# A change to a kernel

A Trainium2 kernel in raw Bass. Each change is traced through the code before it is run; then its result is given, and at the end why.

## The inputs

From the reference program:

~~~python
D_MODEL = 1024
BATCH = 1
SEQ = 512
DEPTH = 2
CTX_LEN = 256
GRID_W = 64
EPS = 1e-6
D_CONV = 512
CONV_WIDTH = 31
GLA_HEADS = 4
GLA_DK = 64
GLA_DV = 128
GLA_QK = GLA_HEADS * GLA_DK
GLA_V = GLA_HEADS * GLA_DV
GLA_RANK = 16
GLA_GATE_NORM = 16.0
GLA_CHUNK = 64
ATT_HEADS = 8
ATT_KV_HEADS = 2
ATT_GROUP = ATT_HEADS // ATT_KV_HEADS
ATT_HD = 64
ATT_Q = ATT_HEADS * ATT_HD
ATT_KV = ATT_KV_HEADS * ATT_HD
ATT_BLOCK = 128
ROPE_AXIS_DIM = ATT_HD // 2
ROPE_THETA = 10000.0
IN_SPLITS = (D_CONV, D_CONV, D_CONV,
             GLA_QK, GLA_QK, GLA_V, GLA_V, GLA_RANK, GLA_RANK,
             ATT_Q, ATT_KV, ATT_KV, ATT_Q,
             D_MODEL, D_MODEL, D_MODEL)
N_IN = sum(IN_SPLITS)
D_INNER = 2 * D_MODEL
D_MLSTM = D_INNER // 2
D_RET = D_INNER - D_MLSTM
N_HEADS_MLSTM = 4
N_HEADS_RET = 4
HD_M = D_MLSTM // N_HEADS_MLSTM
HD_R = D_RET // N_HEADS_RET
CONV_K = 4
CHUNK = 64
ROPE_BASE = 10000.0
D_IN_PROJ = 5 * D_MLSTM + 2 * N_HEADS_MLSTM + 4 * D_RET
def setup_inputs(seed=0):
    out = dict(first_inputs(seed))
    for name, value in second_inputs(seed + 1).items():
        if name != "x":
            out[name + "_2"] = value
    return out
def setup_inputs(seed=0):
    import zlib
    import numpy as np
    out = dict(_drawn_inputs(seed))
    spreads = {}
    factors = {'c_ctx': 2.73,
     'norm_g': 8.0,
     'b_mod': 6.256,
     'b_in': 8.0,
     'conv_dw_b': 8.0,
     'conv_ln_g': 8.0,
     'conv_ln_b': 8.0,
     'gla_b_gate': 7.698,
     'gla_norm_g': 8.0,
     'q_norm_g': 8.0,
     'k_norm_g': 8.0,
     'norm_g_2': 6.852,
     'conv_b_2': 190.577,
     'b_igate_2': 64.0,
     'gn_m_2': 60.093,
     'gn_r_2': 38.239,
     'final_g_2': 22.253}
    for name, (base, spread) in spreads.items():
        noise = np.random.default_rng([zlib.crc32(name.encode()), seed]).standard_normal(out[name].shape)
        drawn = base * np.exp(spread * noise) if base else spread * noise
        out[name] = jnp.asarray(drawn.astype(out[name].dtype))
    for name, factor in factors.items():
        out[name] = (out[name] * factor).astype(out[name].dtype)
    return out
~~~

## The kernel

This version passes the check below. Parts that the changes do not touch are left out, as marked.

~~~python
from contextlib import ExitStack
from itertools import chain
import numpy as np
import concourse.bass as bass
from concourse import mybir
F32 = mybir.dt.float32
I32 = mybir.dt.int32
ALU = mybir.AluOpType
ACT = mybir.ActivationFunctionType
AX = mybir.AxisListType
P = 128
D = 1024
KD = D // P
TC, TX = 256, 512
T = TC + TX
DEPTH = 2
EPS = 1e-6
HALF_PI = float(np.pi / 2)
C_VAL, C_GLU, C_CGATE, C_GQ, C_GK, C_GV, C_GG, C_LR, C_AQ, C_AK, C_AV, C_AG, C_M = (
    0, 512, 1024, 1536, 1792, 2048, 2560, 3072, 3104, 3616, 3744, 3872, 4384)
TAPS, PAD = 31, 15
GLA_CHUNK = 64
RANK = 16
C_MI, C_RQ = 5120, 5128
HEADS2, HD2, TAPS2 = 4, 256, 4
CH = 128
# ... lines 27 to 33 stand in the diff
    i = np.arange(P)
    c[:, K_ID:K_ID + P] = np.eye(P)
    c[:, K_HALF:K_HALF + P] = (i[:, None] // 64 == i[None] // 64) / 64.0
# ... lines 37 to 61 left out
    rope = np.stack([np.cos(ang), np.sin(ang)], 1).astype(np.float32)
    return c, m, rope
def mod_groups(l, a):
    todo = ([(0, g) for g in range(8, 12)] if l == 0 else []) + [(l + 1, g) for g in range(12)]
    n = len(todo) // 4
# ... lines 67 to 81 stand in the diff
            yield [("values", n, c)]
        yield [("turn", n, NCH - 1)]
# ... lines 84 to 95 left out
class Counts:
    def __init__(self, nc, ctx, known):
        self.nc, self.ctx, self.known, self.at, self.sems = nc, ctx, known, {}, {}
    def sem(self, name):
        if name not in self.sems:
            self.sems[name] = self.ctx.enter_context(self.nc.semaphore(name))
        return self.sems[name]
    def mark(self, key, name, count):
        assert key not in self.at, key
        self.at[key] = (name, count)
    def reached(self, key):
        if self.known is None:
            return self.sem("draft"), 1
        name, count = self.known[key]
        return self.sem(name), count
class Lane:
    def __init__(self, counts, eng, who):
        self.m, self.eng, self.who, self.name, self.n = counts, eng, who, None, {}
    def stage(self, name):
        self.name = f"{self.who}_{name}"
        self.n.setdefault(self.name, 0)
    def tell(self, key=None):
        self.n[self.name] += 1
        if key is not None:
            self.m.mark(key, self.name, self.n[self.name])
        return self.m.sem(self.name), 1
    def link(self, ins, key=None):
        ins.then_inc(*self.tell(key))
        self.eng.wait_ge(self.m.sem(self.name), self.n[self.name])
def write_program(nc, I, out, known):
    with ExitStack() as ctx:
        def sb(name, shape, dt=F32):
            return ctx.enter_context(nc.sbuf_tensor(name, shape, dt))
        m = Counts(nc, ctx, known)
        at = m.reached
        const = sb("const", [P, K_END])
        xT = sb("xT", [P, KD, T])
        hT = sb("hT", [P, KD, T])
        RING, SLOT = 4, 2048
        wring = sb("wring", [P, RING, SLOT])
        NSET = 7
        FIRST_SETS, LATER_SETS = [6, 0], [1, 2, 3, 4, 5]
        cols = sb("cols", [P, NSET, P])
        cT = sb("cT", [P, 24])
        modT = sb("modT", [P, 2, 24, 2])
        posi = sb("posi", [P, TX], I32)
        gsT = sb("gsT", [P, KD, 2])
        rstd = sb("rstd", [P, T])
        rope = sb("rope", [P, 2, TX])
# ... lines 145 to 147 left out
        arena = sb("arena", [P, A0 + A1 + A2])
        def cut(at, *shape):
            n = int(np.prod(shape))
            v = arena[:, at:at + n]
            if len(shape) == 2:
                v = v.rearrange("p (a b) -> p a b", b=shape[1])
            elif len(shape) == 3:
                v = v.rearrange("p (a b c) -> p a b c", b=shape[1], c=shape[2])
            return v, at + n
        res, _ = cut(0, 12, T)
# ... lines 158 to 174 left out
        gscan = sb("gscan", [P, T])
# ... lines 176 to 184 left out
        UO = {"c": 0, "x": TC + 2 * PAD}
        cg, _ = cut(A0 + A1, 4, T)
# ... lines 187 to 190 left out
        md, o = cut(A0 + 20 * T, 2, 512)
        assert o <= A0 + A1 + A2, o
        md_first, _ = cut(A0 + 15 * T, 2, 512)
        xin, _ = cut(A0, 6, D)
# ... lines 195 to 206 stand in the diff
        NM, o = cut(o, 260)
        HN, o = cut(o, 256)
        KW, o = cut(o, 256)
        C2, o = cut(o, 2, 260)
        UBs, o = cut(o, TX)
        rI, o = cut(o, TX)
        rF, o = cut(o, TX)
        rM, o = cut(o, TX)
# ... lines 215 to 228 stand in the diff
        ones = const[:, K_ONE:K_ONE + P]
        block = ctx.enter_context(nc.Block())
# ... lines 231 to 236 stand in the diff
        def set1(l):
            return [(I["norm_g"][l], 0, 8), (I["b_mod"][l], 8, 24),
# ... lines 239 to 253 left out
        def col(s, r):
            return cols[:, s, r:r + 1]
        @block.tensor
        def _(eng):
# ... lines 258 to 260 left out
            def claim(*banks):
                for b in banks:
                    if b in last_on:
                        eng.wait_ge(*at(("free", last_on.pop(b))))
            def next_bank(ring, key):
                turn_of[ring] += 1
                b = rings[0][ring][turn_of[ring] % len(rings[0][ring])]
                if b in last_on:
                    eng.wait_ge(*at(("free", last_on[b])))
# ... lines 270 to 272 left out
            def job(ring, key, mms):
                mms(bank[next_bank(ring, key)]).then_inc(*pe.tell(("full", key)))
            def weights(view, K, C, parts=None):
                n = len(plan)
                slot = wring[:, n % RING, 0:K * C].rearrange("p (k c) -> p k c", c=C)
# ... lines 278 to 281 left out
            def used(key):
                plan[-1][1] = key
            def wv(t, c0, C):
                return t[:, c0:c0 + C].rearrange("(k p) c -> p k c", p=P)
            def acc(parts):
                def mms(out):
                    for i, (o_, a, b_) in enumerate(parts):
                        last = eng.matmul(o_(out), a, b_, start=(i == 0), stop=(i == len(parts) - 1))
                    return last
                return mms
            def project(key, w, c, src, K, sg, ring="A", M=P):
                t0, n = SEG[sg]
                job(ring, key, acc([(lambda o_: o_[0:M, 0:n], w[:, k, c:c + M], src[:, k, t0:t0 + n])
                                    for k in range(K)]))
# ... lines 296 to 333 left out
            eng.wait_ge(*at("first rows in"))
# ... lines 335 to 357 left out
            def mod_finish(L, g):
                ncol = 2 if L < 2 else 1
                eng.wait_ge(*at(("mod summed", L, g)))
                i = mod_no[0] % 2
                mod_no[0] += 1
# ... lines 363 to 369 stand in the diff
            mod_no = [0]
            def square_sum(L, k):
                for i, sg in enumerate(["x", "c"] if L < 2 else ["x"]):
                    t0, n = SEG[sg]
                    eng.wait_ge(*at(("squares", L, sg, k)))
                    mm = eng.matmul(bank[4 + i][:, 0:n], ones, hT[:, k, t0:t0 + n], start=(k == 0), stop=(k == KD - 1))
                    mm.then_inc(*pe.tell(("ss", L, sg, k)))
            def gla_core(l, p, d, between, rate):
# ... lines 378 to 392 left out
                if d == 0 and (l, p) != (0, 0):
                    eng.wait_ge(*at(("gla out read", l if p else l - 1, 1 - p)))
# ... lines 395 to 403 left out
                for ui, u in enumerate(order):
# ... lines 405 to 408 left out
                    if outs:
                        eng.wait_ge(*at(("att masked", key, u)))
                        eng.wait_ge(*at(("gla v", l)))
                        for hh in range(2):
                            h = 2 * p + hh
                            c1 = col0 + (hh * 256 if sg == "c" else 0)
                            first = d == 0 and ((sg == "x" and u == 2) or (sg == "c" and u == 0 and hh == 0))
                            last = eng.matmul(accs[sg][hh][:, c1:c1 + P], gv[:, u, h * P:(h + 1) * P],
                                              AM[:, ui % 2, hh * P:(hh + 1) * P], start=first, stop=False,
                                              skip_group_check=True)
# ... lines 419 to 689 left out
            for l in range(DEPTH):
# ... lines 691 to 699 left out
                def gate_cols():
# ... lines 701 to 706 left out
                    eng.wait_ge(*at(("gate rows", l)))
                    job("A", ("gcols", l), mms)
                    def mms2(o_):
                        for h in range(4):
                            last = eng.matmul(o_[:, h * NCH:(h + 1) * NCH], const[0:4, K_SEL + h * P:K_SEL + (h + 1) * P],
                                              rI[0:4, P - 1:TX:P], start=True, stop=True)
                        return last
# ... lines 714 to 719 stand in the diff
                    q, v = qk2[b], vv[b]
                    if kind == "mod load":
                        if l < DEPTH - 1:
# ... lines 723 to 726 left out
                    elif kind == "out":
# ... lines 728 to 733 left out
                        eng.wait_ge(*at(("ys", l, 6)))
                        for k in range(14):
                            eng.matmul(bank[7 - j][:, 0:TX], w_out[j][:, k, :], ys[:, k, :], start=(k == 0), stop=False)
                    elif kind == "gates":
# ... lines 738 to 754 stand in the diff
                                                                     rU[0:4, :], start=True, stop=True))
                    else:
                        c = x[0]
                        k = (l, n, c)
                        ts = slice(c * P, (c + 1) * P)
                        W = HD2 if r else HD2 + 1
                        if kind == "scores":
                            eng.wait_ge(*at(("qk ready", l, n)))
                            job("V", ("s2", k), acc([(lambda o_: o_[:, 0:P], q[:, 2 + j, ts], q[:, j, ts]) for j in range(2)]))
                            if c < NCH - 1:
                                def mms(o_):
                                    for j in range(2):
                                        last = eng.transpose(o_[:, j * P:(j + 1) * P], q[:, 2 + j, ts], ident)
                                    return last
                                eng.wait_ge(*at(("qk ready", l, n)))
# ... lines 770 to 776 stand in the diff
                                job("V", ("inter", k), acc([(lambda o_: o_[:, 0:W], q[:, j, ts], C2[:, j, 0:W])
                                                            for j in range(2)]))
# ... lines 779 to 785 stand in the diff
                            def mms3(o_):
                                for j in range(2):
# ... lines 788 to 792 left out
                for j in range(OUT_EARLY):
                    key = ("y", L, j, "x")
                    eng.wait_ge(*at(("ys", l, 7)))
                    for k in range(14, 16):
                        mm = eng.matmul(bank[7 - j][:, 0:TX], w_out[j][:, k, :], ys[:, k, :], start=False, stop=(k == 15))
                    mm.then_inc(*pe.tell(("full", key)))
# ... lines 799 to 814 left out
            for u in range(4):
                for half in range(2):
# ... lines 817 to 821 left out
                    eng.wait_ge(*at(("h ready", 4, "x", KD - 1)))
                    job("A", ("final", u, half), mms)
        @block.scalar
        def _(eng):
            act = Lane(m, eng, "act")
            act.stage("start")
            def fn(out_, in_, func, key=None, **kw):
# ... lines 829 to 835 stand in the diff
                    evac(("xT", k, g), xT[:, k, t0:t0 + n], 0, n)
            evac(("cols", 6), cols[:, 6, :], 0, P)
            fn(cT[:, :], cols[:, 6, 8:32], ACT.Silu, ("cT",))
# ... lines 839 to 860 left out
            def tiles(name, l, dst, ntile, seg, func=ACT.Identity, b0=None, off=None, first=0):
                for j in range(first, first + ntile):
                    for sg in seg:
                        t0, n = SEG[sg]
                        t1 = off[sg] + PAD if off else t0
                        kw = {"bias": col(l, b0 + j)} if b0 is not None else {}
# ... lines 867 to 948 left out
            for l in range(DEPTH):
# ... lines 950 to 1059 left out
                for a in range(4):
                    mods = mod_groups(l, a)
# ... lines 1062 to 1078 left out
                            modulate(mods[2 + b_][0], [mods[2 + b_][1]])
                            act.stage("merge")
            act.stage("rotary")
# ... lines 1082 to 1088 stand in the diff
                head_of_layer(L)
                act.stage("cell_gates")
# ... lines 1091 to 1097 left out
                def silu(n, j):
                    eng.wait_ge(*at(("conv2", l, n, j)))
                    q = qk2[n % 2]
                    last = j == 3
                    cb = col(s, 96 + (8 if j >= 2 else 0) + 2 * (n % 4) + j % 2)
                    fn(q[:, j, :], q[:, j, :], ACT.Silu, ("qk ready", l, n) if last else None, bias=cb)
                for kind, n, *x in steps2():
# ... lines 1105 to 1109 left out
                    elif kind == "gates":
                        evac(("gcols", l), qcol[:, :, :, :], 0, 64)
                        fn(qcol[:, :, 0, :], qcol[:, :, 0, :], ACT.Exp)
# ... lines 1113 to 1144 stand in the diff
                    elif kind == "scores":
                        c = x[0]
                        k = (l, n, c)
                        if c < NCH - 1:
# ... lines 1149 to 1151 left out
                            elif n:
                                eng.wait_ge(*at(("full", ("dC", (l, n - 1, NCH - 2), 1))))
                            if not r:
                                eng.wait_ge(*at(("gate cols scaled", l)))
                            evac(("kT", k), KW, 0, HD2, ACT.Copy, scale=scale)
                            m.mark(("kw", k), *m.at[("free", ("kT", k))])
                    elif kind == "values":
                        c = x[0]
                        k = (l, n, c)
                        if c or n:
                            eng.wait_ge(*at(("hn", (l, n, c - 1) if c else (l, n - 1, NCH - 1))))
# ... lines 1163 to 1172 left out
        def _(eng):
            dve = Lane(m, eng, "dve")
            dve.stage("start")
            tt = lambda o_, a, b, op, key=None: dve.link(eng.tensor_tensor(o_, a, b, op), key)
            ts = lambda o_, a, s1, s2, op0, op1, key=None: dve.link(
# ... lines 1178 to 1182 left out
            M_, A_, S_ = ALU.mult, ALU.add, ALU.subtract
# ... lines 1184 to 1190 left out
            def modulate(L, g):
                i = len(mods_done) % 2
                slot, count = mod_slot[L, g]
                w = wring[:, slot, :].rearrange("p (k c) -> p k c", c=256)
                eng.wait_ge(m.sem(f"w_slot{slot}"), count)
                if len(mods_done) > 1:
# ... lines 1197 to 1203 stand in the diff
                            ("mod summed", L, g) if (c, k) == (ncol - 1, KD - 1) else None)
                mods_done.append((L, g))
            def norm(L):
# ... lines 1207 to 1209 left out
                if L < 4:
                    eng.wait_ge(*at(("free", (("mod", L), 7, 1))))
# ... lines 1212 to 1224 left out
            def gate_first(l, p, d):
# ... lines 1226 to 1229 left out
                eng.wait_ge(*at("gscan in"))
# ... lines 1231 to 1332 left out
            for l in range(DEPTH):
# ... lines 1334 to 1418 left out
                for a in range(4):
# ... lines 1420 to 1424 left out
                    for b_ in range(3):
                        eng.wait_ge(*at(("free", ("mout", l, a, b_, 1, last))))
# ... lines 1427 to 1430 left out
                eng.wait_ge(*at(("free", (("mod", l), 11, 1))))
# ... lines 1432 to 1443 left out
            PI = float(np.nextafter(np.float32(np.pi), np.float32(0)))
            cp(WT, posi[:, :])
            ts(WT, WT, const[:, K_FREQ:K_FREQ + 1], None, M_, None)
            ts(UBs, WT, float(1 / (2 * np.pi)), 12582912.0, M_, A_)
            ts(UBs, UBs, -12582912.0, None, A_, None)
# ... lines 1449 to 1458 stand in the diff
                dve.link(eng.memset(vv[b][:, :, HD2:HD2 + 1], 1.0))
            dve.link(eng.memset(small[0:4, 32:33], 0.0))
            dve.link(eng.memset(pre[:, :, 0:TAPS2 - 1], 0.0), ("pre zero", 0))
            for l in range(DEPTH):
# ... lines 1463 to 1468 stand in the diff
                eng.wait_ge(*at(("f ln", l)))
                eng.wait_ge(*at(("free", ("if", l))))
# ... lines 1471 to 1479 left out
                if l:
                    eng.wait_ge(*at(("pre read", l - 1, 7, 3)))
                    dve.link(eng.memset(pre[:, :, 0:TAPS2 - 1], 0.0), ("pre zero", l))
                def finish(n, c):
# ... lines 1484 to 1487 left out
                    src = NI
                    if c:
# ... lines 1490 to 1493 left out
                        src = NM
# ... lines 1495 to 1505 left out
                    if n or c:
                        eng.wait_ge(*at(("full", ("hT", (l, n, c - 1) if c else (l, n - 1, NCH - 1)))))
                    if not r:
# ... lines 1509 to 1512 left out
                        src = HN
                    dve.link(eng.bn_stats(small[:, 64:70], src[:, 0:HD2]))
                    dve.link(eng.bn_aggr(small[:, 54:56], small[:, 64:70]), ("var", k))
                    eng.wait_ge(*at(("sd", k)))
                    rcp(small[:, 57:58], small[:, 56:57])
                    ts(HN, src[:, 0:HD2], small[:, 54:55], small[:, 57:58], S_, M_, ("hn", k))
                for kind, n, *x in steps2():
                    h, r = n % 4, n // 4
                    if kind == "mod load":
                        if l < DEPTH - 1:
# ... lines 1523 to 1528 stand in the diff
                    elif kind == "ub":
                        kk = ("ub", l, n)
# ... lines 1531 to 1535 left out
                    elif kind == "scores":
# ... lines 1537 to 1539 left out
                        if n or c:
                            eng.wait_ge(*at(("full", ("intra", (l, n, c - 1) if c else (l, n - 1, NCH - 1)))))
# ... lines 1542 to 1549 left out
                    elif kind == "turn":
# ... lines 1551 to 1554 left out
                        eng.wait_ge(*at(("gates ready", l, n)))
                        for j in range(2):
                            y_ = ys[:, 2 * n + j, c * P:(c + 1) * P]
# ... lines 1558 to 1569 left out
        def _(eng):
            pool = Lane(m, eng, "pool")
            pool.stage("conv")
            def add_product(dst, src, w, scratch):
                pool.link(eng.tensor_scalar(scratch, src, w, 0.0, ALU.mult, ALU.add))
                pool.link(eng.tensor_tensor(dst, dst, scratch, ALU.add))
            for l in range(DEPTH):
# ... lines 1577 to 1580 left out
                for j in range(4):
                    for sg in segs(l):
# ... lines 1583 to 1586 left out
                        for t in range(TAPS):
                            src = up[:, j, UO[sg] + t:UO[sg] + t + n]
# ... lines 1589 to 1594 left out
                m.mark(("conv", l), pool.name, pool.n[pool.name])
            for l in range(DEPTH):
# ... lines 1597 to 1646 stand in the diff
                m.mark(key, name, 16 * n)
            eng.dma_start(const[:, :], I["const"]).then_inc(m.sem("const_in"), 16)
            sig("const_in", 1, "const in")
            eng.dma_start(xin[:, 2:6, :], I["x"][0].rearrange("(u p) d -> p u d", p=P)).then_inc(m.sem("x_in"), 16)
            eng.dma_start(xin[:, 0:2, :], I["ctx"][0].rearrange("(u p) d -> p u d", p=P)).then_inc(m.sem("x_in"), 16)
# ... lines 1652 to 1654 left out
            def load_rows(sets, sem):
                n_ = 0
                for s in sets:
                    if s in (2, 3):
                        eng.dma_start(rows[0:4 * TAPS, s, :], I["conv_dw_w"][s - 2].rearrange("t (j p) -> (t j) p", p=P))\
                           .then_inc(m.sem(sem), 16)
# ... lines 1661 to 1663 left out
                    for v, r0, n in whole:
                        eng.dma_start(rows[r0:r0 + n, s, :], v.rearrange("(r p) -> r p", p=P)).then_inc(m.sem(sem), 16)
                        n_ += 1
                    for v, r0 in halves:
                        for hf in range(2):
                            eng.dma_start(rows[r0:r0 + 1, s, hf * 64:hf * 64 + 64], v.unsqueeze(0)).then_inc(m.sem(sem), 16)
                            n_ += 1
                    if s < 2:
                        for d in range(2):
                            eng.dma_start(rows[B_LR:B_LR + 1, s, 32 * d:32 * d + RANK],
                                          I["b_in"][s, C_LR + RANK * d:C_LR + RANK * (d + 1)].unsqueeze(0)).then_inc(m.sem(sem), 16)
# ... lines 1675 to 1693 left out
            eng.dma_start(gscan[:, :], I["gscan"]).then_inc(m.sem("gscan_in"), 16)
            sig("gscan_in", 1, "gscan in")
            eng.dma_start(rope[:, :, :], I["rope"]).then_inc(m.sem("rope_in"), 16)
# ... lines 1697 to 1730 left out
    const, gscan, rope = shape_constants()
# ... lines 1732 to 1740 left out
    nc, _ = program(program(None)[1])
    r = _run(nc, [arrays], core_ids=[0])
    return r.results[0]["out_0"]
~~~

## The check

Each version is built for the chip and then run in the instruction-level simulator with its race detector on. The run must end, and the outputs must be finite and agree with the reference within bounds. A version can fail by a data race, a semaphore race, a deadlock, NaN or inf, wrong values, a read of memory that it has not written, or a refusal by the build. The simulator fills memory that was never written with NaN and refuses most reads of bytes that still belong to an earlier tile. The race detector takes semaphore waits and drains, with what follows from them, as order. Queue order serves between TensorE's matmuls and transposes, except in the row-tile case below; on another engine it does not order a compute instruction's write after an earlier compute instruction's read, whatever the distance. It also counts as data races, when nothing orders them, two engines on one PSUM bank and 32-partition quadrant, reads included; two matmuls from different row tiles of one tiling mode into one bank and quadrant; and two Pool instructions in which different Q7 cores both read or both write the same 16 partitions, the cores being counted from each operand's start partition. A wait on an engine's compute instruction covers its earlier compute instructions. Most reads of SBUF or PSUM bytes last written under another tensor's name are refused, padding included.

## Change 1, to the kernel above

~~~diff
--- before.py
+++ after.py
@@ -27,7 +27,9 @@
 NCH = TX // CH
 HEAD_TILES = [("k", 0), ("k", 1), ("q", 0), ("q", 1), ("q", 2), ("q", 3)]
 OUT_EARLY = 3
-K_ID, K_HALF, K_ONE, K_PERM, K_CAUS, K_ANTI, K_NEG, K_DEC, K_XI, K_ZETA, K_GCH, K_FREQ, K_SEL, K_END = np.cumsum(
+GROUPS2 = [5, 4]
+SEQ2 = [(l, n, i) for l in range(DEPTH) for n in range(2 * HEADS2) for i in range(GROUPS2[n // HEADS2])]
+K_ID, K_ONE, K_HALF, K_PERM, K_CAUS, K_ANTI, K_NEG, K_DEC, K_XI, K_ZETA, K_GCH, K_FREQ, K_SEL, K_END = np.cumsum(
     [0, 128, 128, 128, 128, 128, 128, 128, 512, 4, 4, 4, 1, 512]).tolist()
 def shape_constants():
     c = np.zeros((P, K_END), np.float32)
@@ -67,15 +69,16 @@
     return todo[a * n:(a + 1) * n]
 def steps2():
     def proj(n):
-        yield [("load", n, 0), ("qk", n, 0)]
-        yield [("qk", n, 1)] + [("mod", n, 2 * n - 3)] * (2 <= n < 8)
-        yield [("load", n, 1), ("qk", n, 2)]
-        yield [("qk", n, 3)]
-        yield [("load", n, 2), ("v", n, 0), ("v", n, 1)]
-        yield [("v", n, 2), ("v", n, 3)] + [("mod load", n, 2 * n - 2)] * (1 <= n < 7)
-        for b in range(1 if n // 4 else 2):
-            yield [("load", n, 3 + b), ("gate", n, b, 0)]
-            yield [("gate", n, b, 1)] + [("mod", n, 2 * n - 2), ("mod load", n, 2 * n - 1)] * (b == 0 and 1 <= n < 7)
+        for i in range(GROUPS2[n // 4]):
+            yield [("load", n, i), ("products", n, i)]
+            mods = []
+            if i == 0 and 2 <= n < 8:
+                mods = [("mod", n, 2 * n - 3)]
+            elif i == 2 and 1 <= n < 7:
+                mods = [("mod load", n, 2 * n - 2)]
+            elif i == 3 and 1 <= n < 7:
+                mods = [("mod", n, 2 * n - 2), ("mod load", n, 2 * n - 1)]
+            yield [("corners", n, i)] + mods
     def core(n):
         for c in range(NCH):
             yield ([("ub", n)] if c == 0 and n < 4 else []) + [("scores", n, c)] + ([("turn", n, c - 1)] if c else [])
@@ -195,12 +198,13 @@
         rows, _ = cut(0, NSET, P)
         xout, _ = cut(0, 4, D)
         ys, o = cut(0, 16, TX)
+        ys_flat = arena[:, 0:16 * TX]
         pre, o = cut(o, 4, TX + TAPS2 - 1 + 1)
         qk2, vv = [None] * 2, [None] * 2
         for b in range(2):
             qk2[b], o = cut(o, 4, TX)
             vv[b], o = cut(o, NCH, 260)
-        zt, o = cut(o, TX)
+        zt, o = cut(o, 2, TX)
         WT, o = cut(o, TX)
         SW, o = cut(o, P)
         NI, o = cut(o, 260)
@@ -215,14 +219,27 @@
         rB, o = cut(o, TX)
         rU, o = cut(o, TX)
         rW, o = cut(o, TX)
+        md2, o = cut(o, 2, 256)
+        tw = [[None] * 3, [None] * 3]
+        for b, i in ((0, 0), (0, 1), (1, 0), (1, 1)):
+            tw[b][i], o = cut(o, 4, P)
+        tw[0][2] = cols[:, 0:4, :]
+        tw[1][2] = const[:, K_HALF:K_HALF + 4 * P].rearrange("p (a b) -> p a b", b=P)
         assert o <= A0 + A1 + A2, (o, A0 + A1 + A2)
+        U1 = gscan[:, TX:TX + TX // 2]
+        U2, W2 = posi[:, 0:256].bitcast(F32), posi[:, 256:512].bitcast(F32)
+        HALF = TX // 2
+        hsum = [hT[:, 0:4, 0:HALF], hT[:, 4:8, 0:HALF], xT[:, 0:4, 0:HALF], xT[:, 4:8, 0:HALF]]
+        quarter = [[hT[:, 4 * kh:4 * kh + 4, TC + th * HALF:TC + (th + 1) * HALF] for kh in range(2)] for th in range(2)]
+        pre_flat = pre.rearrange("p a b -> p (a b)")
+        zt_flat = zt.rearrange("p a b -> p (a b)")
         qcol = sb("qcol", [P, NCH, 4, 4])
         decc = sb("decc", [P, 4, NCH])
         ps = ctx.enter_context(nc.psum_tensor("ps", [P, 8, 512], F32))
         bank = [ps[:, i, :] for i in range(8)]
         NARROW, WIDE = {"A": [0, 1], "V": [2, 3]}, {"A": [0, 1, 4, 5], "V": [2, 3, 6, 7]}
         GLA_RINGS = {"A": [0, 1, 7], "V": [2, 3]}
-        CELL = {"A": [0, 1, 4, 6, 7], "V": [2, 3, 5]}
+        CELL, CELL_PRODUCTS = {"A": [6, 7], "V": [2, 3, 5]}, [0, 1, 4]
         LAST_HEAD = {"A": [0, 1, 4], "V": [2, 3]}
         turn_of, last_on, bank_of = {"A": 0, "V": 0}, {}, {}
         ident = const[:, K_ID:K_ID + P]
@@ -231,6 +248,7 @@
         landed = [0] * RING
         starts, plan = [], []
         mod_slot = {}
+        pair_slot = {}
         SEG = {"x": (TC, TX), "c": (0, TC)}
         def segs(l):
             return ["x", "c"] if l < DEPTH - 1 else ["x"]
@@ -363,7 +381,7 @@
                 for j in range(2):
                     def mms(o_):
                         for c in range(ncol):
-                            last = eng.matmul(o_[:, c:c + 1], (md_first if (L, g) < (0, 8) else md)[:, i, c * 256 + j * P:c * 256 + (j + 1) * P], ones[:, 0:1],
+                            last = eng.matmul(o_[:, c:c + 1], (md2 if L > 2 else md_first if (L, g) < (0, 8) else md)[:, i, c * 256 + j * P:c * 256 + (j + 1) * P], ones[:, 0:1],
                                               start=True, stop=True)
                         return last
                     job("A", (("mod", L), g, j), mms)
@@ -714,6 +732,38 @@
                     job("A", ("decay", l), mms2)
                 w2 = None
                 w_out, out_plan = [], []
+                def product(region, a, b_, first, turned):
+                    for u in range(2 if turned else 1):
+                        for k in range(4):
+                            o_, lhs, rhs = (region[:, u * P:(u + 1) * P], a[:, k, u * P:(u + 1) * P], b_[:, k, :]) if turned else (
+                                region, b_[:, k, :], a[:, k, :])
+                            mm = eng.matmul(o_, lhs, rhs, start=first and u == 0 and k == 0, stop=k == 3, skip_group_check=True)
+                    return mm
+                def products(k, w):
+                    t1, t2, _ = tw[SEQ2.index(k) % 2]
+                    x_, y_ = (CELL_PRODUCTS[(2 * SEQ2.index(k) + z) % 3] for z in range(2))
+                    turned = k[2] == 2
+                    claim(x_)
+                    product(bank[x_][:, 0:HALF], quarter[0][0], w[:, 0:4, 0:P], True, turned).then_inc(*pe.tell(("p1", k)))
+                    eng.wait_ge(*at(("pair sums", k)))
+                    eng.wait_ge(*at(("h sums", l)))
+                    product(bank[x_][:, HALF:TX], hsum[1], t2, False, turned).then_inc(*pe.tell(("p16", k)))
+                    claim(y_)
+                    product(bank[y_][:, 0:HALF], hsum[2], w[:, 0:4, P:2 * P], True, turned).then_inc(*pe.tell(("p7", k)))
+                    product(bank[y_][:, HALF:TX], hsum[0], t1, False, turned).then_inc(*pe.tell(("p5", k)))
+                    bank_of["left", k], bank_of["right", k] = bank[x_], bank[y_]
+                    last_on[x_], last_on[y_] = ("left", k), ("right", k)
+                def corners(k, w):
+                    t4 = tw[SEQ2.index(k) % 2][2]
+                    turned = k[2] == 2
+                    eng.wait_ge(*at(("u2", k)))
+                    product(bank_of["left", k][:, 0:HALF], quarter[0][1], w[:, 4:8, 0:P], False, turned)\
+                        .then_inc(*pe.tell(("full", ("left", k))))
+                    eng.wait_ge(*at(("w2", k)))
+                    product(bank_of["right", k][:, 0:HALF], quarter[1][1], t4, False, turned)
+                    eng.wait_ge(*at(("c22", k)))
+                    product(bank_of["right", k][:, HALF:TX], hsum[3], w[:, 4:8, P:2 * P], False, turned)\
+                        .then_inc(*pe.tell(("full", ("right", k))))
                 for kind, n, *x in steps2():
                     h, r, b = n % 4, n // 4, n % 2
                     base = C_RQ if r else 0
@@ -738,17 +788,14 @@
                         gate_cols()
                     elif kind == "load":
                         w2 = weights(wv(wi, base + x[0] * D + h * HD2, HD2), KD, HD2)
-                    elif kind == "qk":
-                        project(("qk", l, n, x[0]), w2, (x[0] % 2) * P, hT, KD, "x")
-                        used(("full", ("qk", l, n, x[0])))
-                    elif kind == "v":
-                        u = x[0]
-                        job("A", ("v2", l, n, u), acc([(lambda o_: o_[:, 0:HD2], hT[:, k, TC + u * P:TC + (u + 1) * P],
-                                                        w2[:, k, :]) for k in range(KD)]))
-                        used(("full", ("v2", l, n, u)))
-                    elif kind == "gate":
-                        project(("gate2", l, n, x[0], x[1]), w2, x[1] * P, hT, KD, "x")
-                        used(("full", ("gate2", l, n, x[0], x[1])))
+                        slot = (len(plan) - 1) % RING
+                        pair_slot[l, n, x[0]] = slot, landed[slot]
+                        group_plan = len(plan) - 1
+                    elif kind == "products":
+                        products((l, n, x[0]), w2)
+                    elif kind == "corners":
+                        corners((l, n, x[0]), w2)
+                        plan[group_plan][1] = ("full", ("right", (l, n, x[0])))
                     elif kind == "ub":
                         eng.wait_ge(*at(("gate rows", l)))
                         job("V", ("ub", l, n), lambda o_: eng.matmul(o_[:, 0:TX], const[0:4, K_SEL + h * P:K_SEL + (h + 1) * P],
@@ -770,7 +817,8 @@
                                 job("A", ("kT", k), mms)
                         elif kind == "values":
                             eng.wait_ge(*at(("sw", k)))
-                            eng.wait_ge(*at(("v2 ready", l, n)))
+                            eng.wait_ge(*at(("free", ("left", (l, n, 2)))))
+                            eng.wait_ge(*at(("free", ("right", (l, n, 2)))))
                             job("A", ("intra", k), lambda o_: eng.matmul(o_[:, 0:W], SW[:, :], v[:, c, 0:W], start=True, stop=True))
                             if c > 0:
                                 eng.wait_ge(*at(("C", (l, n, c - 1), 1)))
@@ -779,7 +827,6 @@
                             if c < NCH - 1:
                                 for j in range(2):
                                     eng.wait_ge(*at(("kw", k)))
-                                    eng.wait_ge(*at(("v2 ready", l, n)))
                                     job("V", ("dC", k, j), lambda o_: eng.matmul(o_[:, 0:W], KW[:, j * P:(j + 1) * P], v[:, c, 0:W],
                                                                                  start=True, stop=True))
                         elif kind == "turn":
@@ -829,7 +876,10 @@
                 act.link(eng.activation(out_, in_, func, **kw), key)
             def evac(key, out_, lo, n, func=ACT.Copy, rows_=slice(0, P), **kw):
                 eng.wait_ge(*at(("full", key)))
-                fn(out_, bank_of[key][rows_, lo:lo + n], func, ("free", key), **kw)
+                src = bank_of[key][rows_, lo:lo + n]
+                if len(out_.shape) == 3:
+                    src = src.rearrange("p (a b) -> p a b", b=out_.shape[2])
+                fn(out_, src, func, ("free", key), **kw)
             for k in range(KD):
                 for g in ("x", "c"):
                     t0, n = SEG[g]
@@ -1082,7 +1132,7 @@
             eng.wait_ge(*at(("angles", 0)))
             fn(rope[:, 1, :], WT, ACT.Sin)
             eng.wait_ge(*at(("angles", 1)))
-            fn(rope[:, 0, :], zt, ACT.Sin, ("rotary",))
+            fn(rope[:, 0, :], zt[:, 0, :], ACT.Sin, ("rotary",))
             for l in range(DEPTH):
                 L = 2 + l
                 s = L + 2
@@ -1113,32 +1163,34 @@
                         fn(qcol[:, :, 1, :], qcol[:, :, 1, :], ACT.Exp, scale=-1.0)
                         fn(qcol[:, :, 2, :], qcol[:, :, 2, :], ACT.Exp, ("gate cols", l))
                         evac(("decay", l), decc[:, :, :], 0, 16, ACT.Exp)
-                    elif kind == "qk":
-                        j = x[0]
-                        if n or l:
-                            eng.wait_ge(*at(("pre read", l, n - 1, j) if n else ("pre read", l - 1, 7, j)))
-                        if r:
-                            evac(("qk", l, n, j), pre[:, j, 0:TX], 0, TX)
+                    elif kind == "products":
+                        k = (l, n, x[0])
+                        eng.wait_ge(*at(("p1", k)))
+                        fn(U1, bank_of["left", k][:, 0:HALF], ACT.Copy, ("u1", k))
+                    elif kind == "corners":
+                        i = x[0]
+                        key = ("left", (l, n, i))
+                        if i < 2:
+                            if n or l:
+                                eng.wait_ge(*at(("pre read", l, n - 1, 2 * i) if n else ("pre read", l - 1, 7, 2 * i)))
+                            p0 = 0 if r else TAPS2 - 1
+                            evac(key, pre[:, 2 * i, p0:p0 + HALF], 0, HALF)
+                        elif i == 2:
+                            evac(key, vv[b][:, 0:2, 0:P], 0, HALF)
+                        elif i == 3:
+                            f = ACT.Silu if r else ACT.Sigmoid
+                            evac(key, ys[:, 2 * n, 0:HALF], 0, HALF, f)
+                            eng.wait_ge(*at(("free", ("right", (l, n, i)))))
+                            fn(ys_flat[:, 2 * n * TX + HALF:2 * (n + 1) * TX], ys_flat[:, 2 * n * TX + HALF:2 * (n + 1) * TX], f,
+                               ("gates ready" if r else "gate o", l, n))
                         else:
-                            evac(("qk", l, n, j), pre[:, j, TAPS2 - 1:TAPS2 - 1 + TX], 0, TX)
-                            if j:
-                                silu(n, j - 1)
-                    elif kind == "v":
-                        u = x[0]
-                        if not r and u == 0:
-                            silu(n, 3)
-                        evac(("v2", l, n, u), vv[b][:, u, 0:HD2], 0, HD2)
-                        if u == NCH - 1:
-                            m.mark(("v2 ready", l, n), *m.at[("free", ("v2", l, n, u))])
-                    elif kind == "gate":
-                        b_, j = x
-                        key = ("gate2", l, n, b_, j)
-                        if b_ == 1:
-                            if n or j:
-                                eng.wait_ge(*at(("zt free", l, n, j)))
-                            evac(key, zt, 0, TX, ACT.Silu)
-                        else:
-                            evac(key, ys[:, 2 * n + j, :], 0, TX, ACT.Silu if r else ACT.Sigmoid)
+                            if n:
+                                eng.wait_ge(*at(("gates ready", l, n - 1)))
+                            evac(key, zt_flat[:, 0:HALF], 0, HALF, ACT.Silu)
+                            eng.wait_ge(*at(("free", ("right", (l, n, i)))))
+                            fn(zt_flat[:, HALF:], zt_flat[:, HALF:], ACT.Silu, ("gate z", l, n))
+                        if not r and i:
+                            silu(n, i - 1)
                     elif kind == "ub":
                         eng.wait_ge(*at(("wt logs", l, n)))
                         fn(WT, WT, ACT.Exp, ("wt", l, n))
@@ -1197,7 +1249,7 @@
                     eng.wait_ge(*at(("full", (("mod", mods_done[-2][0]), mods_done[-2][1], 1))))
                 ncol, col0 = (2, 0) if L < 2 else (1, 16)
                 for c in range(ncol):
-                    sums = (md_first if (L, g) < (0, 8) else md)[:, i, c * 256:(c + 1) * 256]
+                    sums = (md2 if L > 2 else md_first if (L, g) < (0, 8) else md)[:, i, c * 256:(c + 1) * 256]
                     ts(sums, w[:, 0, :], cT[:, col0 + 8 * c:col0 + 8 * c + 1], None, M_, None)
                     for k in range(1, KD):
                         stt(sums, w[:, k, :], cT[:, col0 + 8 * c + k:col0 + 8 * c + k + 1], sums, M_, A_,
@@ -1449,10 +1501,11 @@
             for c_ in (C1, C2_, C3):
                 stt(WT, UBs, -c_, WT, M_, A_)
             ts(WT, WT, PI, -PI, ALU.min, ALU.max, ("angles", 0))
-            ts(zt, WT, HALF_PI, None, A_, None)
-            ts(UBs, zt, PI, -2 * float(np.pi), ALU.is_gt, M_)
-            tt(zt, zt, UBs, A_)
-            ts(zt, zt, PI, -PI, ALU.min, ALU.max, ("angles", 1))
+            zr = zt[:, 0, :]
+            ts(zr, WT, HALF_PI, None, A_, None)
+            ts(UBs, zr, PI, -2 * float(np.pi), ALU.is_gt, M_)
+            tt(zr, zr, UBs, A_)
+            ts(zr, zr, PI, -PI, ALU.min, ALU.max, ("angles", 1))
             dve.link(eng.memset(gscan[0:4, 0:TX], 1.0))
             dve.link(eng.memset(gscan[0:4, 0:TX:CH], 0.0))
             for b in range(2):
@@ -1463,6 +1516,13 @@
                 L = 2 + l
                 s = L + 2
                 norm(L)
+                dve.stage("h_sums")
+                for k in range(KD):
+                    eng.wait_ge(*at(("h ready", L, "x", k)))
+                tt(hsum[0], quarter[1][0], quarter[1][1], A_)
+                tt(hsum[1], hsum[0], quarter[0][0], S_)
+                tt(hsum[2], quarter[0][0], quarter[1][0], S_)
+                tt(hsum[3], quarter[0][1], hsum[1], S_, ("h sums", l))
                 dve.stage("cell_gates")
                 R = slice(0, 4)
                 v3 = lambda x_: x_[R, :].rearrange("p (a b) -> p a b", b=CH)
@@ -1523,6 +1583,52 @@
                             dve.stage("modulation")
                             modulate(L + 1, x[0])
                             dve.stage("cell")
+                    elif kind == "products":
+                        i = x[0]
+                        k = (l, n, i)
+                        left, right = bank_of["left", k], bank_of["right", k]
+                        eng.wait_ge(*at(("u1", k)))
+                        eng.wait_ge(*at(("p16", k)))
+                        tt(U2, left[:, HALF:TX], U1, A_, ("u2", k))
+                        eng.wait_ge(*at(("p7", k)))
+                        tt(W2, right[:, 0:HALF], U2, A_, ("w2", k))
+                        if i < 2 and (n or l):
+                            for j in (2 * i, 2 * i + 1):
+                                eng.wait_ge(*at(("pre read", l, n - 1, j) if n else ("pre read", l - 1, 7, j)))
+                        if i < 2:
+                            p0 = HALF if r else HALF + TAPS2 - 1
+                            c22 = pre[:, 2 * i + 1, p0:p0 + HALF]
+                        elif i == 2:
+                            c22 = vv[b][:, 2:4, P:2 * P]
+                        else:
+                            if i == 4 and n:
+                                eng.wait_ge(*at(("gates ready", l, n - 1)))
+                            c22 = ys[:, 2 * n + 1, HALF:TX] if i == 3 else zt[:, 1, HALF:TX]
+                        d_, w_ = right[:, HALF:TX], W2
+                        if i == 2:
+                            d_, w_ = (z.rearrange("p (a b) -> p a b", b=P) for z in (d_, w_))
+                        eng.wait_ge(*at(("p5", k)))
+                        tt(c22, d_, w_, A_, ("c22", k))
+                    elif kind == "corners":
+                        i = x[0]
+                        k = (l, n, i)
+                        right = bank_of["right", k]
+                        eng.wait_ge(*at(("full", ("right", k))))
+                        if i == 2:
+                            u_ = U2.rearrange("p (a b) -> p a b", b=P)
+                            tt(vv[b][:, 2:4, 0:P], right[:, 0:HALF].rearrange("p (a b) -> p a b", b=P), u_, A_)
+                            tt(vv[b][:, 0:2, P:2 * P], right[:, HALF:TX].rearrange("p (a b) -> p a b", b=P), u_, A_, ("free", ("right", k)))
+                        else:
+                            if i < 2:
+                                a0 = 2 * i * (TX + TAPS2) + HALF + (0 if r else TAPS2 - 1)
+                                both = pre_flat[:, a0:a0 + 2 * (HALF + TAPS2)].rearrange("p (a b) -> p a b", b=HALF + TAPS2)[:, :, 0:HALF]
+                            elif i == 3:
+                                a0 = 2 * n * TX + HALF
+                                both = ys_flat[:, a0:a0 + TX].rearrange("p (a b) -> p a b", b=HALF)
+                            else:
+                                both = zt_flat[:, HALF:HALF + TX].rearrange("p (a b) -> p a b", b=HALF)
+                            tt(both, right.rearrange("p (a b) -> p a b", b=HALF), U2.unsqueeze(1).broadcast_to([P, 2, HALF]), A_,
+                               ("free", ("right", k)))
                     elif kind == "gates":
                         eng.wait_ge(*at(("gate cols", l)))
                         ts(qcol[:, :, 2, :], qcol[:, :, 2, :], 1.0 / 16, None, M_, None, ("gate cols scaled", l))
@@ -1597,50 +1703,66 @@
                 L = 2 + l
                 s = L + 2
                 pool.stage("cell")
+                def pair_sums(k):
+                    at_ = SEQ2.index(k)
+                    slot, count = pair_slot[k]
+                    w = wring[:, slot, :].rearrange("p (k c) -> p k c", c=2 * P)
+                    t1, t2, t4 = tw[at_ % 2]
+                    eng.wait_ge(m.sem(f"w_slot{slot}"), count)
+                    if at_ >= 2:
+                        eng.wait_ge(*at(("full", ("right", SEQ2[at_ - 2]))))
+                    pool.link(eng.tensor_tensor(t1, w[:, 0:4, P:2 * P], w[:, 0:4, 0:P], ALU.subtract))
+                    pool.link(eng.tensor_tensor(t2, w[:, 4:8, P:2 * P], t1, ALU.subtract))
+                    pool.link(eng.tensor_tensor(w[:, 0:4, P:2 * P], w[:, 4:8, P:2 * P], w[:, 0:4, P:2 * P], ALU.subtract))
+                    pool.link(eng.tensor_tensor(t4, w[:, 4:8, 0:P], t2, ALU.subtract), ("pair sums", k))
+                def taps(n, j):
+                    h, q = n % 4, qk2[n % 2]
+                    eng.wait_ge(*at(("free", ("left", (l, n, j // 2)))))
+                    eng.wait_ge(*at(("free", ("right", (l, n, j // 2)))))
+                    if n >= 2:
+                        eng.wait_ge(*at(("full", ("hT", (l, n - 2, NCH - 1)))))
+                    eng.wait_ge(*at(("pre zero", l)))
+                    for t in range(TAPS2):
+                        src = pre[:, j, t:t + TX]
+                        w = col(s, 32 + 16 * t + (8 if j >= 2 else 0) + 2 * h + j % 2)
+                        if t == 0:
+                            pool.link(eng.tensor_scalar(q[:, j, :], src, w, None, ALU.mult))
+                        else:
+                            add_product(q[:, j, :], src, w, UBs)
+                    m.mark(("conv2", l, n, j), pool.name, pool.n[pool.name])
+                    m.mark(("pre read", l, n, j), pool.name, pool.n[pool.name])
+                def turned_pair(n, i):
+                    q = qk2[n % 2]
+                    eng.wait_ge(*at(("free", ("left", (l, n, i)))))
+                    eng.wait_ge(*at(("free", ("right", (l, n, i)))))
+                    eng.wait_ge(*at(("full", ("hT", (l, n - 2, NCH - 1)))))
+                    eng.wait_ge(*at(("rotary",)))
+                    a, b_ = pre[:, 2 * i, 0:TX], pre[:, 2 * i + 1, 0:TX]
+                    for out_, x1, x2, op in ((q[:, 2 * i, :], a, b_, ALU.subtract), (q[:, 2 * i + 1, :], b_, a, ALU.add)):
+                        pool.link(eng.tensor_tensor(out_, x1, rope[:, 0, :], ALU.mult))
+                        pool.link(eng.tensor_tensor(UBs, x2, rope[:, 1, :], ALU.mult))
+                        pool.link(eng.tensor_tensor(out_, out_, UBs, op))
+                    for j in (2 * i, 2 * i + 1):
+                        m.mark(("pre read", l, n, j), pool.name, pool.n[pool.name])
+                    if i:
+                        m.mark(("qk ready", l, n), pool.name, pool.n[pool.name])
+                pair_sums((l, 0, 0))
                 for kind, n, *x in steps2():
-                    h, r, b = n % 4, n // 4, n % 2
-                    q = qk2[b]
-                    if kind == "qk":
-                        j = x[0]
-                        eng.wait_ge(*at(("free", ("qk", l, n, j))))
-                        if n >= 2:
-                            eng.wait_ge(*at(("full", ("hT", (l, n - 2, NCH - 1)))))
-                        if not r:
-                            eng.wait_ge(*at(("pre zero", l)))
-                            for t in range(TAPS2):
-                                src = pre[:, j, t:t + TX]
-                                w = col(s, 32 + 16 * t + (8 if j >= 2 else 0) + 2 * h + j % 2)
-                                if t == 0:
-                                    pool.link(eng.tensor_scalar(q[:, j, :], src, w, None, ALU.mult))
-                                else:
-                                    add_product(q[:, j, :], src, w, UBs)
-                            m.mark(("conv2", l, n, j), pool.name, pool.n[pool.name])
-                            m.mark(("pre read", l, n, j), pool.name, pool.n[pool.name])
-                        elif j % 2:
-                            eng.wait_ge(*at(("rotary",)))
-                            a, b_ = pre[:, j - 1, 0:TX], pre[:, j, 0:TX]
-                            for out_, x1, x2, op in ((q[:, j - 1, :], a, b_, ALU.subtract), (q[:, j, :], b_, a, ALU.add)):
-                                pool.link(eng.tensor_tensor(out_, x1, rope[:, 0, :], ALU.mult))
-                                pool.link(eng.tensor_tensor(UBs, x2, rope[:, 1, :], ALU.mult))
-                                pool.link(eng.tensor_tensor(out_, out_, UBs, op))
-                            for jj in (j - 1, j):
-                                m.mark(("pre read", l, n, jj), pool.name, pool.n[pool.name])
-                            if j == 3:
-                                m.mark(("qk ready", l, n), pool.name, pool.n[pool.name])
-                    elif kind == "gate" and not r:
-                        b_, j = x
-                        if b_ == 1:
-                            eng.wait_ge(*at(("free", ("gate2", l, n, 1, j))))
-                            pool.link(eng.tensor_tensor(ys[:, 2 * n + j, :], ys[:, 2 * n + j, :], zt, ALU.mult))
-                            if j == 0:
-                                m.mark(("zt free", l, n, 1), pool.name, pool.n[pool.name])
-                            else:
-                                m.mark(("gates ready", l, n), pool.name, pool.n[pool.name])
-                                if n < 3:
-                                    m.mark(("zt free", l, n + 1, 0), pool.name, pool.n[pool.name])
-                    elif kind == "gate" and x[1] == 1:
-                        eng.wait_ge(*at(("free", ("gate2", l, n, 0, 1))))
-                        m.mark(("gates ready", l, n), *m.at[("free", ("gate2", l, n, 0, 1))])
+                    h, r = n % 4, n // 4
+                    if kind == "products":
+                        i = x[0]
+                        if i == 0 and 0 < n <= 4:
+                            eng.wait_ge(*at(("gate o", l, n - 1)))
+                            eng.wait_ge(*at(("gate z", l, n - 1)))
+                            y_ = ys[:, 2 * n - 2:2 * n, :]
+                            pool.link(eng.tensor_tensor(y_, y_, zt, ALU.mult), ("gates ready", l, n - 1))
+                        later = SEQ2[SEQ2.index((l, n, i)) + 1:][:1]
+                        if later and later[0][0] == l:
+                            pair_sums(later[0])
+                        if i and not r:
+                            taps(n, i - 1)
+                        elif 0 < i < 3:
+                            turned_pair(n, i - 1)
         @block.sync
         def _(eng):
             def sig(name, n, key):
~~~

### Trace

1. Hunks in order.
 - Constants: K_ONE now comes before K_HALF, and GROUPS2 and SEQ2 are new.
 - steps2: each head emits load, products and corners per group, five groups for n<4 and four after.
 - Arena: ys_flat, zt of [2,TX], md2 and tw. Reuse: tw[0][2] in cols 0:4, tw[1][2] in 512 columns of const, U1 in gscan, U2 and W2 in posi, hsum in hT and xT context columns.
 - Banks: CELL A becomes [6,7] and products rotate over 0, 1, 4.
 - pair_slot records slot and load count. The modulation sums pick md2 for L>2.
 - Tensor: product, products and corners replace the projections. The v2 waits become free left and free right.
 - Scalar: evac handles 3-D outputs, copies P1 to U1, evacuates left and applies gate functions in place.
 - Vector: zr, h sums, U2, W2, c22 and the final two corners.
 - Pool: pair_sums, taps, turned_pair and the zt product.

2. Is the algebra right? With A as h quarters (token half, K half) and B as weight quarters, hsum gives S1=A21+A22, S2=S1-A11, S3=A11-A21, S4=A12-S2. Pool gives t1=B12-B11, t2=B22-t1, T3=B22-B12 in place, and t4=B21-t2. Left holds P1 and S2·t2; right holds S3·T3 and S1·t1. U2=P1+P6 and W2=U2+P7, so c22=P5+W2. Corners add A12·B21 to P1, A22·t4 to P7 and S4·B22 to P5, then U2 is added to the right bank. All four blocks are Winograd's. B22 stays intact at `w[:, 4:8, P:2 * P]`, and B21 is only read.

3. Do the blocks land in place? The pre row pitch is 512+4=516. For i=1, non-r, a0=2·516+256+3=1291. The second block starts 260 later, at 1551=3·516+3, which is row 3 at offset 3. The slice ends at 1811, below 2064. For ys, a0=2n·512+256, so C21 fills the end of row 2n and C12 the start of row 2n+1. The turned group gives token tiles: left to vv[0:2,0:P], c22 to vv[2:4,P:2P], the rest by u_. Shapes agree.

4. Do the accumulate bits hold? The P1 product has start only at u=0, k=0. By the Trainium skill's PSUM page this clears the whole 2 KiB bank's bits, so the u=1 tile and the HALF region overwrite first and then add. The corner on left adds to P1 because its bits are set. The right bank's start is P7's and P5 follows with start False. No second start clears a partial, since products(k+1) claims a bank only after its free key. Numerically sound.

5. U1 has one buffer. Can Scalar overwrite it before Vector reads it? Group k+1's `("p1", k)` matmul follows corners(k) on TensorE, which did `eng.wait_ge(*at(("u2", k)))`. TensorE completes matmuls in order, so Scalar's next write follows the read.

6. Does Pool overwrite t1, t2 or t4 early? `if at_ >= 2:` waits on full right of group at_-2, the last matmul of that group, and tw has two sets. T3 overwrites B12 in the slot: no matmul reads B12 itself, and P1 reads only columns 0:P. Clean.

7. Now the banks, first trip k=(0,0,0): index 0, so x_=CELL_PRODUCTS[0]=0 and y_=CELL_PRODUCTS[1]=1. TensorE issues
 `product(bank[x_][:, 0:HALF], ...).then_inc(*pe.tell(("p1", k)))`.
 Scalar does `eng.wait_ge(*at(("p1", k)))` and then `fn(U1, bank_of["left", k][:, 0:HALF], ACT.Copy, ("u1", k))`, reading bank 0, columns 0:256, all partitions. Does TensorE stay off bank 0 meanwhile? Its next waits are `("pair sums", k)`, incremented by Pool, and `("h sums", l)`, incremented by Vector. Then it writes `bank[x_][:, HALF:TX]`, bank 0, columns 256:512.
 Neither wait names u1. Pool's pair_sums(k) waits on the weight load and on full right of k-2; Vector's h sums wait on h ready. None of those follows Scalar's copy of this k. The columns are disjoint, but the PSUM page says two engines on one bank and quadrant collide even at disjoint columns. The check counts the same pairing as a race.

8. Might some later order close it? `("u1", k)` is waited on only by Vector before U2, which gates corners, after p16 was issued. In a middle trip, index 7, x_=CELL_PRODUCTS[14%3=2]=4: pair sums were computed a group ahead, so TensorE runs straight from p1 into the second product while Scalar copies bank 4. The last group of a layer has the same shape. The conflict recurs for every group.

9. Does the right bank have the same fault? TensorE signals p7 and immediately writes P5 into `bank[y_][:, HALF:TX]`. Vector waits for p7 and reads `right[:, 0:HALF]` for W2, with `("p5", k)` waited on only afterwards. U1 and p16 precede that read but say nothing of P5. So Vector's read and TensorE's write meet in bank y_.

10. In corners, `eng.wait_ge(*at(("w2", k)))` releases the A22 product into right[0:HALF] while Vector's c22 reads right[HALF:TX]; c22 is waited on only before the next product. This is a third same-bank pair. The left corner is better ordered: U2's read is awaited by u2, and Scalar's evac waits for full left.

11. Deadlock? Taps(n,0) at products 1 waits for free of group 0, made at corners 0. Silu(n,i-1) at corners i needs taps issued at products i. Gates ready n-1 is issued at products (n,0), before zt is needed at i=4. For r heads Scalar marks it itself. Nothing is circular.

12. Operands: Pool touches only SBUF. Vector adds take one PSUM input each, the other being U1, U2 or W2 in SBUF. Each matmul output stays within a bank. tw[1][2] covers K_HALF, K_PERM, K_CAUS and K_ANTI; any later cell readers would be in left-out lines, so this stays open. The arena total cannot be formed, and its assert is unseen in value.

13. Weighing: algebra, placement and slot reuse hold. The PSUM pairs of steps 7, 9 and 10 lack any ordering wait and occur in every group, met first at Scalar's U1 copy against the P6 matmul. The overwritten constants would be a later, uncertain fault. The forecast is a data race by bank conflict.

Verdict before the run: it fails with a data race (chance of passing: 10 in 100).

### Result

The version failed with a data race.

~~~text
PsumBankConflict: PSUM bank conflict (core 0): Activation READ(ps) and the earlier PE WRITE(ps) both use PSUM bank 0, partitions 0-31, and nothing orders them: the earlier instruction is PE instruction #3951 and engine Activation is only synchronized with PE instructions through #3947.
Prior Instruction I-5930 :  PE Matmult out=[dt.float32@ps_set+256:[[4096, 128], [1, 256]]] in=[dt.float32@hT_set+5376:[[6144, 128], [1, 256]], dt.float32@arena_set+24640:[[25856, 128], [1, 128]]] start_tensor_calc=False stop_tensor_calc=True tile_size=(128, 128) tile_position=(0, 0)  update:S[pe_proj2]++1
Current Instruction I-13490 : ACT Activation wait:S[pe_proj2]>=2 out=[dt.float32@gscan_set+512:[[768, 128], [1, 256]]] in=[dt.float32@ps_set:[[4096, 128], [1, 256]], 0, 1, 0] func=ActivationFunctionType.Copy  update:S[act_cell]++1
~~~

## Trying a fix

Step 7 found this. PE #3951 ends S2·t2 in bank 0, columns 256:512, while Activation, synchronized only through #3947, copies P1 out of columns 0:256 into U1. TensorE must wait for `("u1", k)`; steps 9 and 10 name the same slip in the right bank, mended too.

~~~diff
--- before.py
+++ after.py
@@ -748,4 +748,5 @@
                     eng.wait_ge(*at(("pair sums", k)))
                     eng.wait_ge(*at(("h sums", l)))
+                    eng.wait_ge(*at(("u1", k)))
                     product(bank[x_][:, HALF:TX], hsum[1], t2, False, turned).then_inc(*pe.tell(("p16", k)))
                     claim(y_)
@@ -760,7 +761,6 @@
                     product(bank_of["left", k][:, 0:HALF], quarter[0][1], w[:, 4:8, 0:P], False, turned)\
                         .then_inc(*pe.tell(("full", ("left", k))))
-                    eng.wait_ge(*at(("w2", k)))
+                    eng.wait_ge(*at(("c22", k)))
                     product(bank_of["right", k][:, 0:HALF], quarter[1][1], t4, False, turned)
-                    eng.wait_ge(*at(("c22", k)))
                     product(bank_of["right", k][:, HALF:TX], hsum[3], w[:, 4:8, P:2 * P], False, turned)\
                         .then_inc(*pe.tell(("full", ("right", k))))
@@ -1591,5 +1591,5 @@
                         eng.wait_ge(*at(("p16", k)))
                         tt(U2, left[:, HALF:TX], U1, A_, ("u2", k))
-                        eng.wait_ge(*at(("p7", k)))
+                        eng.wait_ge(*at(("p5", k)))
                         tt(W2, right[:, 0:HALF], U2, A_, ("w2", k))
                         if i < 2 and (n or l):
@@ -1608,5 +1608,4 @@
                         if i == 2:
                             d_, w_ = (z.rearrange("p (a b) -> p a b", b=P) for z in (d_, w_))
-                        eng.wait_ge(*at(("p5", k)))
                         tt(c22, d_, w_, A_, ("c22", k))
                     elif kind == "corners":
~~~

The second left product now follows the U1 copy. Vector reads the right bank only after P5, which also covers P7, and TensorE writes that bank again only after c22, which covers W2. No cycle appears: the U1 copy waits on P1, and c22 on matmuls already issued and on earlier Pool work. What remains is the reuse of constants, columns and arena space, whose other readers are partly left out, so a hidden second fault is possible but less likely. Chance of passing: 66 in 100.

The patched version failed with a data race.

~~~text
RaceCondition: Single-core race (core 0)
WRITE(arena) without proper synchronization with prior op READ(arena) which is PE instruction #4460, but this WRITE is only synchronized with PE instructions through #4455.
Prior Instruction I-6648 :  PE Matmult wait:S[dve_cell]>=140 out=[dt.float32@ps_set+1536:[[4096, 128], [1, 257]]] in=[dt.float32@arena_set+15912:[[25856, 128], [1, 257]], dt.float32@arena_set+19000:[[25856, 128], [1, 128]]] start_tensor_calc=True stop_tensor_calc=True tile_size=(128, 128) tile_position=(0, 0)  update:S[pe_proj2]++1
Current Instruction I-18613 : DVE TensorTensor wait:S[dve_cell]>=142 out=[dt.float32@arena_set+16040:[[25856, 128], [260, 2], [1, 128]]] in=[dt.float32@ps_set+768:[[4096, 128], [1, 256]], dt.float32@posi_set+256:[[512, 128], [1, 256]]] op=AluOpType.add  update:S[dve_cell]++1
~~~

### A second try, on top of the first

The bank conflicts are gone; a second fault that the first hid now shows. DVE I-18613 is the c22 add: it reads bank 1, columns 256:512, and W2, and writes arena 16040, which is `vv[1][:, 2:4, P:2 * P]`, since `vv[1]` starts at 15392. PE #4460 reads chunk 2 of the same buffer at 15912 with the second half of KW: the dC product of an odd head. Scalar and TensorE alternate `vv[b]` by head, but the Vector loop sets only `h, r`. Its `b` is likely still 1 from `for b in range(2):` before the memsets, so the change's new `vv[b]` lines there put an even head's blocks into the buffer in use. The repair must give Vector `n % 2`; one assignment serves c22 and both corner adds. An extra wait would leave `vv[0]` unfilled.

~~~diff
--- before.py
+++ after.py
@@ -1578,5 +1578,5 @@
                     ts(HN, src[:, 0:HD2], small[:, 54:55], small[:, 57:58], S_, M_, ("hn", k))
                 for kind, n, *x in steps2():
-                    h, r = n % 4, n // 4
+                    h, r, b = n % 4, n // 4, n % 2
                     if kind == "mod load":
                         if l < DEPTH - 1:
~~~

Vector then writes the buffer that TensorE reads for that head, whose earlier readers belong to the head two before. Those matmuls likely precede this group on TensorE, so the p5 wait covers them. No count or space changes. A left-out Vector line that relied on the stale `b` is improbable. Later heads, the turned groups of layer 1 and the numerical bounds have not yet been reached by a run, and they carry the remaining risk. Chance of passing: 72 in 100.

The patched version passed the check.

The run confirms the last patch: with `n % 2`, Vector fills the buffer of its head. It adds no wait and gives up nothing. The first patch makes TensorE hold the second left product for the U1 copy; no run tested its right-bank hunks alone. "leave `vv[0]` unfilled" is too strong: Scalar still writes one corner. That `b` was still 1 in the Vector loop rested on left-out lines; the address in the second message and the pass with `n % 2` bear it out. The patched version was not run on a chip.

## Why change 1 failed

The deciding rule is in the check's text and in the Trainium skill's PSUM page: accesses by two engines are kept apart by bank and quadrant, so disjoint columns do not help. Before the change each projection went whole into a bank through `job`, with one full signal after its last matmul, and `next_bank` waited for the free key before the bank was written again. The change put two products into one bank and released a reader between them.

The fault is real on a chip as well: where the two accesses overlap in time, the page gives a PSUM_COLLISION error and mostly wrong data for the colliding reader.

The second rule is that a loop name keeps its last value within the function of its engine. Before the change `evac(("v2", l, n, u), vv[b][:, u, 0:HD2], 0, HD2)` filled the value rows on Scalar, and Vector needed no `b` for them. The new Vector lines take three of the four blocks.

The trace in hindsight. The forecast was right, by step 7, and the first message confirms its pair. Steps 9 and 10 name two further pairs; no message shows them, and the patched version orders both.

Step 13 is false: "algebra, placement and slot reuse hold". For even n, c22 and the last two corners of the value group went to `vv[1]` instead of `vv[0]`, and the second message shows such a write. Step 3 tested only offsets and shapes. Wrong values would be likely as well, but no run reached them.

Step 12's doubt about the overwritten constants rested on left-out lines. The patched version keeps that overlay, so the check settles it for the simulator.

To carry over. When a reader of a PSUM bank is released between two matmuls into that bank, check that the next matmul into the same bank and 32-partition quadrant waits for the reader, whatever the columns. When a block starts using a loop name such as `b` on another engine, find where that engine's function sets it.
